# A change to a kernel

A Trainium2 kernel in raw Bass. Each change is traced through the code before it is run; then its result is given, and at the end why.

## The inputs

From the reference program:

~~~python
D_MODEL = 1024
BATCH = 1
SEQ = 1024
DEPTH = 2
N_EVEN = (DEPTH + 1) // 2
N_ODD = DEPTH // 2
MLA_HEADS = 8
MLA_NOPE = 64
MLA_ROPE = 32
MLA_V = 64
MLA_Q_RANK = 256
MLA_KV_RANK = 128
MLA_COLS = MLA_Q_RANK + MLA_KV_RANK + MLA_ROPE
MLA_SCALE = (MLA_NOPE + MLA_ROPE) ** -0.5
Q_BLOCK = 128
GDN_HEADS = 8
GDN_DK = 64
GDN_DV = 64
GDN_CONV = 4
GDN_CHUNK = 64
GDN_QKV = GDN_HEADS * (2 * GDN_DK + GDN_DV)
GDN_COLS = GDN_QKV + 2 * GDN_HEADS + GDN_HEADS * GDN_DV
HY_IN = MLA_COLS + GDN_COLS
HY_MIX = MLA_HEADS * MLA_V + GDN_HEADS * GDN_DV
RET_HEADS = 8
RET_DK = D_MODEL // RET_HEADS
RET_DV = 2 * D_MODEL // RET_HEADS
RET_CHUNK = 128
RET_IN = RET_HEADS * (2 * RET_DK + 2 * RET_DV)
RET_MIX = RET_HEADS * RET_DV
N_GROUPS = 4
EXPERTS_PER_GROUP = 8
N_EXPERTS = N_GROUPS * EXPERTS_PER_GROUP
TOP_K_IN_GROUP = 2
EXPERT_FF = 512
MOE_BLOCK = 128
ROPE_BASE = 10000.0
LN_EPS = 1e-5
RMS_EPS = 1e-6
DEEPNORM_ALPHA = (2.0 * DEPTH) ** 0.25
N_MOD = 6
~~~

The reference program's inputs, by name, type and shape:

~~~text
x: float32 [1, 1024, 1024]
c: float32 [1, 1024]
positions: int32 [1, 1024]
ada_w: float32 [2, 1024, 6144]
ada_b: float32 [2, 6144]
ln_mix_g: float32 [2, 1024]
ln_mix_b: float32 [2, 1024]
ln_ffn_g: float32 [2, 1024]
ln_ffn_b: float32 [2, 1024]
hy_w_in: float32 [1, 1024, 2480]
mla_q_norm: float32 [1, 256]
mla_w_uq: float32 [1, 256, 768]
mla_kv_norm: float32 [1, 128]
mla_w_ukv: float32 [1, 128, 1024]
gdn_conv_w: float32 [1, 4, 1536]
gdn_a_log: float32 [1, 8]
gdn_dt_bias: float32 [1, 8]
gdn_norm: float32 [1, 64]
hy_w_out: float32 [1, 1024, 1024]
ret_w_in: float32 [1, 1024, 6144]
ret_gn_g: float32 [1, 2048]
ret_gn_b: float32 [1, 2048]
ret_w_out: float32 [1, 2048, 1024]
moe_w_group: float32 [2, 1024, 4]
moe_b_group: float32 [2, 4]
moe_w_expert: float32 [2, 1024, 32]
moe_b_expert: float32 [2, 32]
moe_w_gate: float32 [2, 32, 1024, 512]
moe_w_up: float32 [2, 32, 1024, 512]
moe_w_down: float32 [2, 32, 512, 1024]
~~~

## The kernel

This version passes the check below. Parts that the changes do not touch are left out, as marked.

~~~python
import math
from contextlib import ExitStack
import numpy as np
import concourse.bass as bass
from concourse import mybir
from concourse.alu_op_type import AluOpType as ALU
P = 128
D = 1024
T = 1024
NT = T // P
KD = D // P
DEPTH = 2
NMOD = 6
# ... lines 14 to 16 left out
NEG = -1.0e30
HEADS = 8
# ... lines 19 to 27 left out
RDK, RDV = 128, 256
RET_MIX = HEADS * RDV
NG, EPG = 4, 8
NE = NG * EPG
FF = 512
PAIRS = 2 * T
NBLK = PAIRS // P + NE
QUAD = 4
NFREQ = RDK // 2
# ... lines 37 to 39 left out
I32 = mybir.dt.int32
# ... lines 41 to 43 left out
class Chain:
    def __init__(self, eng, sem, base=0):
        self.eng, self.sem, self.base, self.n = eng, sem, base, 0
    def mark(self, ins):
        ins.then_inc(self.sem, 1)
        self.n += 1
    def do(self, ins):
        self.mark(ins)
        self.eng.wait_ge(self.sem, self.base + self.n)
class Program:
# ... lines 54 to 56 left out
        self.stages, self.left, self.cleared = 0, [], []
    def sb(self, ctx, name, shape, dt=F32):
        return ctx.enter_context(self.nc.sbuf_tensor(name, shape, dt))
    def ps(self, ctx, name, shape, dt=F32):
        return ctx.enter_context(self.nc.psum_tensor(name, shape, dt))
    def sems(self, ctx, tag, *names):
        while self.cleared and self.cleared[0][0] < self.stages:
            for h in self.cleared.pop(0)[1]:
                self.nc.release_semaphore(h)
        got = [self.nc.alloc_semaphore(f"{tag}_{n}") for n in names]
        ctx.callback(self.left.extend, got)
        return got
    def columns(self, t):
        return self.hT[:, :, t * P:(t + 1) * P]
    def clear_left(self):
        nums = [h.num for h in self.left]
        if nums:
            self.nc.clear_and_free_semaphores(list(self.left))
# ... lines 75 to 82 left out
def ada_panel(io, v, kk):
    layer, m = v // NMOD, v % NMOD
    return io["ada_w"][layer, kk * P:(kk + 1) * P, m * D:(m + 1) * D]
def constants(g, x):
    nc, io = g.nc, g.io
    k = g.keep
    g.ident = g.sb(k, "ident", [P, P])
    g.ones = g.sb(k, "ones", [P, P])
    g.upto = g.sb(k, "upto", [P, P])
    g.before = g.sb(k, "before", [P, P])
    g.future = g.sb(k, "future", [P, P])
    g.futureT = g.sb(k, "futureT", [P, P])
    g.cos = g.sb(k, "cos", [P, NT, NFREQ])
    g.sin = g.sb(k, "sin", [P, NT, NFREQ])
    g.cols = g.sb(k, "cols", [P, P])
    g.convw = g.sb(k, "convw", [P, CONV, CT])
# ... lines 99 to 106 stand in the diff
        pos = g.sb(ctx, "pos", [P, NT])
        freq = g.sb(ctx, "freq", [P, NFREQ])
        ang = g.sb(ctx, "ang", [P, NT, NFREQ])
        turn = g.sb(ctx, "turn", [P, NT, NFREQ])
        turn_i = g.sb(ctx, "turn_i", [P, NT, NFREQ], I32)
        wada = g.sb(ctx, "wada", [P, FIRST, KD, D])
        part = g.sb(ctx, "part", [P, D])
        pv = g.ps(ctx, "pv", [P, 512])
        pm = g.ps(ctx, "pm", [P, 512])
        (vec_in, pos_in, consts, posf, angs, rope_arg, ropes, turned, colsok, cactok, added, freqs, parts,
         weighed) = g.sems(
            ctx, "c", "vec_in", "pos_in", "consts", "posf", "angs", "rope_arg", "ropes", "turned", "colsok", "cactok",
            "added", "freqs", "parts", "weighed")
        w_in = g.sems(ctx, "c", *[f"w_in{i}" for i in range(FIRST * KD)])
        block = g.stage(ctx)
        @block.sync
        def _(sp):
# ... lines 124 to 132 left out
            for t in range(NT):
                sp.dma_start(g.xin[:, t, :], x[t * P:(t + 1) * P, :]).then_inc(g.x_in, 16)
        @block.gpsimd
        def _(pool):
# ... lines 137 to 143 left out
            ch.mark(pool.affine_select(out=g.ident[:, :], in_=g.ident[:, :], compare_op=ALU.not_equal, fill=1.0,
                                       base=0, pattern=[[-1, P]], channel_multiplier=1))
            ch.mark(pool.affine_select(out=g.upto[:, :], in_=g.ones[:, :], compare_op=ALU.is_ge, fill=0.0,
                                       base=0, pattern=[[1, P]], channel_multiplier=-1))
            ch.mark(pool.affine_select(out=g.before[:, :], in_=g.ones[:, :], compare_op=ALU.is_gt, fill=0.0,
                                       base=0, pattern=[[1, P]], channel_multiplier=-1))
            ch.mark(pool.affine_select(out=g.future[:, :], in_=g.future[:, :], compare_op=ALU.is_ge, fill=NEG,
                                       base=0, pattern=[[1, P]], channel_multiplier=-1))
            ch.do(pool.affine_select(out=g.futureT[:, :], in_=g.futureT[:, :], compare_op=ALU.is_ge, fill=NEG,
                                     base=0, pattern=[[-1, P]], channel_multiplier=1))
# ... lines 154 to 159 stand in the diff
            pe.wait_ge(vec_in, 5 * 16)
            pe.transpose(pv[:, 0:NV + KD + 3], rows[0:NV + KD + 3, :], g.ident[0:NV + KD + 3, 0:NV + KD + 3])\
                .then_inc(turned, 1)
            pe.transpose(pv[:, P:P + CONV * CT], crow[:, :], g.ident[0:CONV * CT, 0:CONV * CT]).then_inc(turned, 1)
# ... lines 164 to 180 left out
        def _(dve):
            dve.wait_ge(turned, 2)
# ... lines 183 to 228 left out
class Turn:
# ... lines 230 to 232 left out
        self.turned, self.act_out, self.dve_out = g.sems(ctx, tag, "turned", "act_out", "dve_out")
        self.shift, self.scale = g.mod[:, layer, 3 * which, :], g.mod[:, layer, 3 * which + 1, :]
    def tensor(self, pe, t, z):
        for half, out in enumerate((self.act_out, self.dve_out)):
            if t:
                pe.wait_ge(out, t)
            for j in range(4):
                kk = 4 * half + j
                mm = pe.transpose(self.pt[half][:, j * P:(j + 1) * P], z[:, kk * P:(kk + 1) * P], self.g.ident[:, :])
            mm.then_inc(self.turned, 1)
    def scalar(self, act, t, out):
        act.wait_ge(self.turned, 2 * t + 1)
        for kk in range(4):
            ins = act.activation(out[:, kk, :], self.pt[0][:, kk * P:(kk + 1) * P], ACT.Identity,
                                 bias=self.shift[:, kk:kk + 1], scale=self.scale[:, kk:kk + 1])
        ins.then_inc(self.act_out, 1)
    def vector(self, dve, t, out):
        dve.wait_ge(self.turned, 2 * t + 2)
        for kk in range(4, 8):
            ins = dve.tensor_scalar(out[:, kk, :], self.pt[1][:, (kk - 4) * P:(kk - 3) * P],
# ... lines 253 to 272 left out
def bc(ap, shape):
    return ap.to_broadcast(list(shape))
class GatedDelta:
    def __init__(self, g, ctx):
        sb = lambda name, shape: g.sb(ctx, "gd_" + name, shape)
# ... lines 278 to 285 left out
def gdn_convolve(g, o, d):
    nc, io = g.nc, g.io
    w_dram = io["hy_w_in"][0].rearrange("(k p) n -> p k n", p=P)
    H = HEADS
# ... lines 290 to 294 left out
        rn = [g.sb(ctx, f"gc_rn{u}", [P, T]) for u in range(2)]
# ... lines 296 to 314 left out
        flat = lambda t: t[:, :, :].rearrange("p t h -> p (t h)")
# ... lines 316 to 499 left out
        b_in, = g.sems(ctx, "hi", "b_in")
        ada_in = g.sems(ctx, "hi", *[f"ada_in{i}" for i in range(KD)])
# ... lines 502 to 682 left out
def attention(g, o):
    nc, io = g.nc, g.io
    NB = T // P
    ITEMS = [(u, i) for u in range(2) for i in range(NB)]
    HALVES = [(n, b) for n, (u, i) in enumerate(ITEMS) for b in range(i // 4 + 1)]
    NI, NH = len(ITEMS), len(HALVES)
# ... lines 689 to 704 left out
        (w_in, krok, staged, kd, qd, kok, qok, scored, maxed, probs, turned, pTok, pv, topd, invd, normed, oTd, oTok) = g.sems(
            ctx, "at", "w_in", "krok", "staged", "kd", "qd", "kok", "qok", "scored", "maxed", "probs", "turned", "pTok",
            "pv", "topd", "invd", "normed", "oTd", "oTok")
# ... lines 708 to 826 left out
def delta_rule(g, o, d):
    nc = g.nc
    H, C, B = HEADS, P, 16
    W = H * GD
    with ExitStack() as ctx:
        sb = lambda name, shape, dt=F32: g.sb(ctx, "dr_" + name, shape, dt)
# ... lines 833 to 837 left out
        LT, AT = ring("LT", 3, [P, H, C]), ring("AT", 3, [P, H, C])
        kdec, v = ring("kdec", 4, [P, H, GD]), ring("v", 3, [P, H, GD])
        U, X, XT = ring("U", 2, [64, B, B]), ring("X", 2, [64, B, B]), ring("XT", 2, [64, B, B])
# ... lines 841 to 850 left out
        bank = [g.ps(ctx, f"dr_b{i}", [P, 512]) for i in range(8)]
# ... lines 852 to 854 left out
        S = dict(zip(names, g.sems(ctx, "dr", *names)))
# ... lines 856 to 861 left out
        tok = lambda c: slice(c * C, (c + 1) * C)
# ... lines 863 to 1311 left out
class ResidualNorm:
    def __init__(self, g, ctx, tag, x_dram, out_dram, layer, gate, gain, bias, NX, NZ, turn):
        self.NX, self.NZ, self.turn = NX, NZ, turn
        self.g, self.x_dram, self.out_dram = g, x_dram, out_dram
        self.gain_row, self.bias_row = gain, bias
        self.gate = g.mod[:, layer, gate, :]
        sb = lambda name, shape: g.sb(ctx, f"{tag}_{name}", shape)
# ... lines 1319 to 1321 left out
        self.diag = sb("diag", [P, KD, P])
# ... lines 1323 to 1329 left out
        self.S = dict(zip(names, g.sems(ctx, tag, *names)))
        self.x_in = g.sems(ctx, tag, *[f"x_in{i}" for i in range(self.NX)])
        self.stored = g.sems(ctx, tag, *[f"stored{i}" for i in range(self.NZ)])
# ... lines 1333 to 1355 left out
        for kk in range(KD):
# ... lines 1357 to 1377 left out
        S, z = self.S, self.z[t % self.NZ]
# ... lines 1379 to 1383 left out
        dve.tensor_tensor(z[:, :], y, self.gate_b[:, :], ALU.mult).then_inc(S["zmul"], 1)
# ... lines 1385 to 1396 left out
        S, r = self.S, self.rstd[:, t:t + 1]
# ... lines 1398 to 1403 left out
        S, z = self.S, self.z[t % self.NZ]
# ... lines 1405 to 1408 left out
    def scalar(self, act):
        S = self.S
        for t in range(NT):
# ... lines 1412 to 1415 left out
            act.activation(z[:, :], z[:, :], ACT.Identity, bias=self.nmr[:, t:t + 1],
                           scale=self.rstd[:, t:t + 1]).then_inc(S["normed"], 1)
            if t:
                self.turn.scalar(act, t - 1, self.g.columns(t - 1))
    def tensor(self, pe, t):
        pe.wait_ge(self.S["done"], t + 1)
        self.turn.tensor(pe, t, self.z[t % self.NZ])
    def pool(self, pool, t):
        S, z = self.S, self.z[t % self.NZ]
# ... lines 1425 to 1428 left out
class Router:
    N = NG + NE
    def __init__(self, g, ctx, tag, layer):
        self.g, self.io, self.layer = g, g.io, layer
        right = lambda name, shape: ctx.enter_context(g.nc.sbuf_tensor(f"{tag}_{name}", shape, F32, side="right"))
        self.w, self.bias = right("w", [P, KD, self.N]), right("bias", [P, self.N])
        self.L = right("L", [P, NT, self.N])
        self.w_in, self.b_in, self.sums, self.copied, self.back, self.done = g.sems(
            ctx, tag, "w_in", "b_in", "sums", "copied", "back", "done")
    def loads(self, sp):
        io, layer = self.io, self.layer
        sp.dma_start(self.bias[:, 0:NG], io["moe_b_group"][layer].partition_broadcast(P)).then_inc(self.b_in, 16)
        sp.dma_start(self.bias[:, NG:self.N], io["moe_b_expert"][layer].partition_broadcast(P)).then_inc(self.b_in, 16)
        with self.g.nc.allow_non_contiguous_dma(reason="the group logits' weights, 16 bytes a row"):
            sp.dma_start(self.w[:, :, 0:NG], io["moe_w_group"][layer].rearrange("(k p) n -> p k n", p=P))\
# ... lines 1444 to 1452 stand in the diff
        mm.then_inc(self.sums, 1)
    def copy_tiles(self, act, n, out, bank, first, last):
        cols = slice(first * P, last * P)
# ... lines 1456 to 1462 stand in the diff
        mm.then_inc(self.back, 1)
    def add_bias(self, dve, bank):
        dve.wait_ge(self.b_in, 32)
        dve.wait_ge(self.back, 3)
        dve.tensor_tensor(self.L[:, :, :], bank[:, 0:NT * self.N].rearrange("p (t n) -> p t n", n=self.N),
                          bc(self.bias[:, :].unsqueeze(1), [P, NT, self.N]), ALU.add).then_inc(self.done, 1)
def mix_out(g, tag, mixT, nk, w, x_dram, out_dram, layer, router):
    nc, io = g.nc, g.io
    with ExitStack() as ctx:
        turn = Turn(g, ctx, f"{tag}t", layer, 1)
        rn = ResidualNorm(g, ctx, tag, x_dram, out_dram, layer, 2, io["ln_mix_g"][layer], io["ln_mix_b"][layer],
                          NX=16 // nk + 1, NZ=16 // nk + 2, turn=turn)
        ws = g.sb(ctx, f"{tag}_w", [P, nk, D])
        py = [g.ps(ctx, f"{tag}_py{i}", [P, D]) for i in range(3)]
        logit_rows = rn.diag[0:router.N, :, :].rearrange("n k p -> n (k p)")
        proj, = g.sems(ctx, tag, "proj")
        w_in = g.sems(ctx, tag, *[f"w_in{i}" for i in range(nk // 4)])
        block = g.stage(ctx)
        wr = w.rearrange("(k p) n -> p k n", p=P)
        @block.sync
        def _(sp):
            for c in range(nk // 4):
                sp.dma_start(ws[:, 4 * c:4 * c + 4, :], wr[:, 4 * c:4 * c + 4, :]).then_inc(w_in[c], 16)
            router.loads(sp)
            rn.traffic(sp)
        @block.tensor
        def _(pe):
            rn.gate_rows(pe, py[2])
            for t in range(NT):
                if t == 2:
                    pe.wait_ge(rn.S["gatec"], 1)
                if t >= 3:
                    pe.wait_ge(rn.S["zmul"], t - 2)
                for kk in range(nk):
                    for half in range(2):
                        if t == 0 and half == 0 and kk % 4 == 0:
                            pe.wait_ge(w_in[kk // 4], 16)
                        mm = pe.matmul(py[t % 3][:, half * 512:(half + 1) * 512], mixT[:, kk, t * P:(t + 1) * P],
                                       ws[:, kk, half * 512:(half + 1) * 512], start=(kk == 0), stop=(kk == nk - 1))
# ... lines 1502 to 1519 stand in the diff
            rn.vector(dve, proj, py)
            router.add_bias(dve, py[0])
        @block.scalar
        def _(act):
# ... lines 1524 to 1532 stand in the diff
                rn.pool(pool, t)
class RetentionWeights:
    def __init__(self, g, ctx):
        self.w = [ctx.enter_context(g.nc.sbuf_tensor(f"ret_w{u}", [P, KD, 2 * RDK + 2 * RDV], F32, side="right"))
                  for u in range(2)]
        self.w_in = g.sems(ctx, "ret", "w_in0", "w_in1")
# ... lines 1539 to 1552 left out
def retention(g, mixT, rw):
# ... lines 1554 to 1559 left out
    with ExitStack() as ctx:
        sb = lambda name, shape, dt=F32: g.sb(ctx, f"ret_{name}", shape, dt)
# ... lines 1562 to 1589 left out
        S = dict(zip(names, g.sems(ctx, "ret", *names)))
        block = g.stage(ctx)
        before = lambda s: max(s, 0)
        after = lambda s: s + 1
# ... lines 1594 to 1672 left out
        def _(act):
# ... lines 1674 to 1680 left out
            def take(s):
# ... lines 1682 to 1686 left out
                for i in range(2):
                    ins = act.activation(qk[s % 2][:, i, :], p_qkv[s % 2][:, i * RDK:(i + 1) * RDK], ACT.Copy,
                                         scale=decay[:, i, h:h + 1])
# ... lines 1690 to 1722 left out
        def _(dve):
# ... lines 1724 to 1745 left out
            def mask(s):
                dve.wait_ge(S["scored"], after(s))
                dve.wait_ge(S["out"], before(s - 1))
                dve.tensor_tensor(scores[s % 2][:, :], p_scores[:, 0:P], g.upto[:, :], ALU.mult)\
                    .then_inc(S["masked"], 1)
            def finish(s):
                h, t, st = s // NT, s % NT, state[s % 2]
# ... lines 1753 to 1762 left out
            def centre(s):
                dve.wait_ge(S["roots"], after(s))
                dve.wait_ge(S["back"], before(s - 3))
                dve.tensor_scalar(z[s % 4][:, :], p_out[:, 0:RDV], mv[s % 2][:, 0:1], rstd[s % 2][:, 0:1],
                                  ALU.subtract, ALU.mult).then_inc(S["norms"], 1)
# ... lines 1768 to 1774 left out
                if 0 <= s - 1 < STEPS:
                    mask(s - 1)
class Routing:
# ... lines 1778 to 1818 stand in the diff
        tokf = sb("tokf", [P, NBLK + QUAD])
        usf = sb("usf", [1, 2])
# ... lines 1821 to 1828 stand in the diff
        def _(sp):
# ... lines 1830 to 1839 stand in the diff
            for c in range(2):
                mm = pe.matmul(pgate[c * 64:c * 64 + 64, :], g.ones[:, 0:64], diag[:, 4 * c:4 * c + 4, :], start=True,
# ... lines 1842 to 1855 stand in the diff
                    mm = pe.matmul(pl[c * 64:c * 64 + 64, s_ * NBLK:(s_ + 1) * NBLK], g.ident[:, s_ * 64:s_ * 64 + 64],
                                   pairf[:, :], start=True, stop=True, skip_group_check=True)
            mm.then_inc(S["dealt"], 1)
        @block.scalar
        def _(act):
            act.wait_ge(S["grp"], 1)
# ... lines 1862 to 1867 stand in the diff
        def _(dve):
            ch = Chain(dve, S["steps"])
# ... lines 1870 to 1905 stand in the diff
            ch.do(dve.reciprocal(gs[:, :], gs[:, :]))
            dve.wait_ge(S["dexp"], 1)
            ts(tw[:, :], ex[:, :], 1.0, None, ALU.add)
# ... lines 1909 to 1978 stand in the diff
        io = g.io
        self.g, self.ctx, self.tag = g, ctx, tag
        self.gu = [g.sb(ctx, f"{tag}_gu{u}", [P, 2, KD, FF]) for u in range(self.AHEAD)]
        self.d = [g.sb(ctx, f"{tag}_d{u}", [P, FF // P, D]) for u in range(2)]
        self.gu_in = g.sems(ctx, tag, *[f"gu_in{u}" for u in range(QUAD)])
        self.d_in = g.sems(ctx, tag, "d_in0", "d_in1")
        self.gate_w = io["moe_w_gate"][layer].rearrange("e (p k) f -> e p k f", p=P)
# ... lines 1986 to 1989 left out
    def load_gu(self, sp, u, e):
        one = lambda ap: ap.rearrange("a p k n -> (a p) k n")
        sp.dma_start(self.gu[u][:, 0, :, :], one(self.gate_w[bass.ds(e, 1)])).then_inc(self.gu_in[u], 16)
        sp.dma_start(self.gu[u][:, 1, :, :], one(self.up_w[bass.ds(e, 1)])).then_inc(self.gu_in[u], 16)
# ... lines 1994 to 2002 left out
def experts(g, tag, r, ew, x_dram, y_dram, layer):
# ... lines 2004 to 2006 left out
    FH, DH = FF // 2, D // 2
    QUADS = NBLK // QUAD
    shift, scale = g.ffn_mod[:, layer, 0, :], g.ffn_mod[:, layer, 1, :]
    ew.last_slot()
    with ExitStack() as ctx:
# ... lines 2012 to 2018 stand in the diff
        hidT = sb("hidT", [P, 2, KF // 2, 2, HALF])
        y = [sb(f"y{u}", [P, 2, DH]) for u in range(2)]
        px = [g.ps(ctx, f"{tag}_px{i}", [P, 512]) for i in range(2)]
# ... lines 2022 to 2030 stand in the diff
        def quad_last(eng):
            return eng.value_load(r.used[0:1, 1:2], min_val=NE // QUAD - 1, max_val=QUADS - 1)
        def reach(eng, sem, value):
# ... lines 2034 to 2036 left out
        full = r.full[:, :].rearrange("a (m u) -> a m u", u=QUAD)
# ... lines 2038 to 2041 left out
        def _(sp):
# ... lines 2043 to 2061 left out
            for u in range(1, QUAD):
                e = sp.value_load(expert[0:1, bass.ds(end, 1), u], min_val=0, max_val=NE - 1)
                load_d(end, u, e)
        @block.gpsimd
        def _(pool):
            tk = r.token[:, :].rearrange("p (m u) -> p m u", u=QUAD)
            def gather(m, u, col):
                k, b = turns(m, u, 0)
# ... lines 2070 to 2076 stand in the diff
                                        bounds_check=T - 1, oob_is_err=False)\
                    .then_inc(pairs["x_in"][b], 16)
            yd = y_dram.rearrange("r (c n) -> (r c) n", c=2)
            dest = r.dest[:, :, :].rearrange("p s (m u) -> p m u s", u=QUAD)
            def scatter(m, u, dst):
                k, b = turns(m, u, 0)
                pool.wait_ge(S["ya"], m * QUAD + (u + 1))
                pool.wait_ge(S["yb"], m * QUAD + (u + 1))
                reach(pool, pairs["stored"][b], k * 32)
                pool.tensor_copy(didx[b][:, :], dst).then_inc(pairs["didxd"][b], 1)
                pool.wait_ge(pairs["didxd"][b], k + 1)
                pool.sem_inc(S["asked"], 1)
                for s in range(2):
# ... lines 2090 to 2099 stand in the diff
                    gather(m, u, tk[:, bass.ds(m, 1), u])
                    scatter(m - 1, u, dest[:, bass.ds(m - 1, 1), u, :].rearrange("p a s -> p (a s)"))
            end = quad_last(pool)
            gather(end + 1, 0, tk[:, bass.ds(end + 1, 1), 0])
            for u in range(QUAD):
                scatter(end, u, dest[:, bass.ds(end, 1), u, :].rearrange("p a s -> p (a s)"))
        @block.tensor
        def _(pe):
            def turn(m, u):
                k, b = turns(m, u, 0)
                pe.wait_ge(pairs["x_in"][b], k * 16 + 16)
                for half in range(2):
# ... lines 2112 to 2115 left out
                    mm.then_inc(S["xt_b"] if half else S["xt_a"], 1)
# ... lines 2117 to 2150 left out
                    pe.sem_inc(S["down_b"], 1)
# ... lines 2152 to 2161 left out
                    pe.sem_inc(S["gu_b"], 1)
# ... lines 2163 to 2217 left out
            act.sem_inc(S["left"], 1)
# ... lines 2219 to 2263 left out
def combine(g, tag, r, y_dram, x_dram, out_dram, layer, ahead=None):
    nc, io = g.nc, g.io
    NR, NB = 4, 3
    with ExitStack() as ctx:
        sb = lambda name, shape: g.sb(ctx, f"{tag}_{name}", shape)
# ... lines 2269 to 2276 left out
        py = [g.ps(ctx, f"{tag}_py{i}", [P, D]) for i in range(NB)]
        turn = Turn(g, ctx, f"{tag}t", layer + 1, 0) if ahead else None
        names = "vec_in weighed summed stat moments rooted rstdd nmrd normed gained done".split()
        S = dict(zip(names, g.sems(ctx, tag, *names)))
        r_in = g.sems(ctx, tag, *[f"r_in{b}" for b in range(NR)])
        stored = g.sems(ctx, tag, *[f"stored{b}" for b in range(NR)])
# ... lines 2283 to 2318 left out
        def _(dve):
# ... lines 2320 to 2324 left out
            for n in range(NT + 3):
# ... lines 2326 to 2342 left out
                if 0 <= n - 2 < NT:
# ... lines 2344 to 2347 left out
                    dve.tensor_tensor(z[t % NR][:, :], z[t % NR][:, :], gain_b[:, :], ALU.mult).then_inc(S["gained"], 1)
# ... lines 2349 to 2351 left out
        def _(act):
            for n in range(NT + 3):
# ... lines 2354 to 2356 left out
                if 1 <= n <= NT:
                    t = n - 1
                    act.wait_ge(S["nmrd"], t + 1)
                    if t >= NR:
                        act.wait_ge(stored[t % NR], 16 * (t // NR))
                        if turn:
                            act.wait_ge(turn.turned, 2 * (t - NR + 1))
                    act.activation(z[t % NR][:, :], py[t % NB][:, :], ACT.Identity, bias=nmr[:, t:t + 1],
                                   scale=rstd[:, t:t + 1]).then_inc(S["normed"], 1)
# ... lines 2366 to 2368 left out
        def _(pool):
            pool.wait_ge(S["vec_in"], 32)
            for t in range(NT):
                pool.wait_ge(S["gained"], t + 1)
                pool.tensor_tensor(z[t % NR][:, :], z[t % NR][:, :], bias_b[:, :], ALU.add).then_inc(S["done"], 1)
                pool.wait_ge(S["done"], t + 1)
                pool.dma_start(out_dram[t * P:(t + 1) * P, :], z[t % NR][:, :]).then_inc(stored[t % NR], 16)
            for b in range(NR):
                pool.wait_ge(stored[b], 16 * (NT // NR))
def moe(g, tag, x_dram, out_dram, layer, turned, router, following=None):
    with ExitStack() as ctx:
# ... lines 2380 to 2386 stand in the diff
        combine(g, f"{tag}c", r, g.y_dram, x_dram, out_dram, layer, ahead)
    return ahead
def turned_rows(g, ctx, tag):
    g.hT = ctx.enter_context(g.nc.sbuf_tensor(f"hT_{tag}", [P, KD, T], F32, side="right"))
def build(nc, io, out):
# ... lines 2392 to 2399 left out
    with g.keep:
# ... lines 2401 to 2403 left out
        g.x_in, = g.sems(xctx, "m0", "x_all")
        constants(g, x)
        with ExitStack() as mixer:
# ... lines 2407 to 2419 left out
            router = Router(g, ffn0, "f0l", 0)
            mix_out(g, "mo0", o.mixT, KD, io["hy_w_out"][0], x, x1, 0, router)
        ahead = moe(g, "f0", x1, x2, 0, ffn0, router, retention_ahead)
        with ExitStack() as mixer:
# ... lines 2424 to 2427 left out
            router = Router(g, ffn1, "f1l", 1)
# ... lines 2429 to 2436 left out
def kernel(**inputs):
# ... lines 2438 to 2443 left out
    for name in _INS:
        a = _np.ascontiguousarray(inputs[name])
        arrays[f"in_{name}_dram"] = a
        io[name] = nc.dram_tensor(f"in_{name}_dram", a.shape, _mybir.dt.from_np(a.dtype), kind="ExternalInput").ap()
# ... lines 2448 to 2451 left out
~~~

## The check

Each version is built for the chip and then run in the instruction-level simulator with its race detector on. The run must end, and the outputs must be finite and agree with the reference within bounds. A version can fail by a data race, a semaphore race, a deadlock, NaN or inf, wrong values, a read of memory that it has not written, or a refusal by the build. The simulator fills memory that was never written with NaN and refuses most reads of bytes that still belong to an earlier tile. The race detector takes semaphore waits and drains, with what follows from them, as order. Queue order serves between TensorE's matmuls and transposes, except in the row-tile case below; on another engine it does not order a compute instruction's write after an earlier compute instruction's read, whatever the distance. It also counts as data races, when nothing orders them, two engines on one PSUM bank and 32-partition quadrant, reads included; two matmuls from different row tiles of one tiling mode into one bank and quadrant; and two Pool instructions in which different Q7 cores both read or both write the same 16 partitions, the cores being counted from each operand's start partition. A wait on an engine's compute instruction covers its earlier compute instructions. Most reads of SBUF or PSUM bytes last written under another tensor's name are refused, padding included.

## Change 1, to the kernel above

~~~diff
--- before.py
+++ after.py
@@ -99,8 +99,14 @@
     g.mod = g.sb(k, "mod", [P, DEPTH, NMOD, KD])
     g.ffn_mod = g.sb(k, "ffn_mod", [P, DEPTH, 2, KD])
     g.cact = g.sb(k, "cact", [P, KD])
+    g.iota = g.sb(k, "iota", [P, P])
+    g.tok = g.sb(k, "tok", [P, 2, NT])
+    g.low_half = g.sb(k, "low_half", [P, 1])
     NV = DEPTH * NMOD * KD
     with ExitStack() as ctx:
+        iota_i = g.sb(ctx, "iota_i", [P, P], I32)
+        tok_i = g.sb(ctx, "tok_i", [P, NT], I32)
+        counted, = g.sems(ctx, "c", "counted")
         rows = g.sb(ctx, "rows", [P, P])
         crow = g.sb(ctx, "crow", [CONV * CT, P])
         pos_i = g.sb(ctx, "pos_i", [P, NT], I32)
@@ -154,6 +160,13 @@
             inv = 1.0 / (np.float32(10000.0) ** (np.arange(NFREQ, dtype=np.float32) / np.float32(NFREQ)))
             for i in range(NFREQ):
                 pool.memset(freq[:, i:i + 1], float(inv[i])).then_inc(freqs, 1)
+            ch = Chain(pool, counted)
+            ch.mark(pool.iota(iota_i[:, :], [[1, P]], base=0, channel_multiplier=0))
+            ch.do(pool.iota(tok_i[:, :], [[P, NT]], base=1, channel_multiplier=1))
+            ch.mark(pool.tensor_copy(g.iota[:, :], iota_i[:, :]))
+            ch.do(pool.tensor_copy(g.tok[:, 0, :], tok_i[:, :]))
+            ch.mark(pool.tensor_scalar(g.tok[:, 1, :], g.tok[:, 0, :], float(T), None, ALU.add))
+            ch.do(pool.tensor_scalar(g.low_half[:, :], g.tok[:, 0, 0:1], P // 2 + 0.5, None, ALU.is_gt))
         @block.tensor
         def _(pe):
             pe.wait_ge(consts, 9)
@@ -1444,9 +1457,11 @@
                 .then_inc(self.w_in, 16)
             sp.dma_start(self.w[:, :, NG:self.N], io["moe_w_expert"][layer].rearrange("(k p) n -> p k n", p=P))\
                 .then_inc(self.w_in, 16)
-    def sum_tiles(self, pe, bank, first, last):
+    def sum_tiles(self, pe, bank, first, last, turn):
         if first == 0:
             pe.wait_ge(self.w_in, 32)
+        pe.wait_ge(turn.act_out, last)
+        pe.wait_ge(turn.dve_out, last)
         cols = slice(first * P, last * P)
         for kk in range(KD):
             mm = pe.matmul(bank[0:self.N, cols], self.w[:, kk, :], self.g.hT[:, kk, cols], start=(kk == 0), stop=(kk == KD - 1))
@@ -1456,7 +1471,7 @@
         act.wait_ge(self.sums, n)
         act.copy(out[:, cols], bank[0:self.N, cols]).then_inc(self.copied, 1)
     def turn_tiles(self, pe, n, bank, rows, first, last):
-        pe.wait_ge(self.copied, n)
+        pe.wait_ge(self.copied, min(n, 3))
         for t in range(first, last):
             mm = pe.transpose(bank[:, t * self.N:(t + 1) * self.N], rows[:, t * P:(t + 1) * P],
                               self.g.ident[0:self.N, 0:self.N])
@@ -1502,18 +1517,16 @@
                 mm.then_inc(proj, 1)
                 if t:
                     rn.tensor(pe, t - 1)
-            pe.wait_ge(rn.turn.act_out, NT - 1)
-            pe.wait_ge(rn.turn.dve_out, NT - 1)
+            pe.wait_ge(rn.S["zmul"], NT - 2)
+            router.sum_tiles(pe, py[2], 0, 4, rn.turn)
+            router.sum_tiles(pe, py[2], 4, NT - 2, rn.turn)
+            rn.tensor(pe, NT - 1)
+            router.sum_tiles(pe, py[2], NT - 2, NT - 1, rn.turn)
             pe.wait_ge(rn.S["zmul"], NT - 1)
-            router.sum_tiles(pe, py[2], 0, 4)
-            router.sum_tiles(pe, py[2], 4, NT - 1)
             router.turn_tiles(pe, 1, py[0], logit_rows, 0, 4)
-            router.turn_tiles(pe, 2, py[0], logit_rows, 4, NT - 1)
-            rn.tensor(pe, NT - 1)
-            pe.wait_ge(rn.turn.act_out, NT)
-            pe.wait_ge(rn.turn.dve_out, NT)
-            router.sum_tiles(pe, py[2], NT - 1, NT)
-            router.turn_tiles(pe, 3, py[0], logit_rows, NT - 1, NT)
+            router.turn_tiles(pe, 2, py[0], logit_rows, 4, NT - 2)
+            router.sum_tiles(pe, py[2], NT - 1, NT, rn.turn)
+            router.turn_tiles(pe, 4, py[0], logit_rows, NT - 2, NT)
         @block.vector
         def _(dve):
             rn.gate_diag(dve)
@@ -1524,9 +1537,9 @@
             rn.gate_copy(act, py[2])
             rn.scalar(act)
             router.copy_tiles(act, 1, logit_rows, py[2], 0, 4)
-            router.copy_tiles(act, 2, logit_rows, py[2], 4, NT - 1)
+            router.copy_tiles(act, 2, logit_rows, py[2], 4, NT - 2)
             rn.turn.scalar(act, NT - 1, g.columns(NT - 1))
-            router.copy_tiles(act, 3, logit_rows, py[2], NT - 1, NT)
+            router.copy_tiles(act, 4, logit_rows, py[2], NT - 2, NT)
         @block.gpsimd
         def _(pool):
             for t in range(NT):
@@ -1778,41 +1791,43 @@
     def __init__(self, g, ctx, tag):
         self.weight = g.sb(ctx, f"{tag}_weight", [P, NT, 2])
         self.gate = g.sb(ctx, f"{tag}_gate", [P, D // 2])
+        self.xg = [g.sb(ctx, f"{tag}_xg{u}", [P, D]) for u in range(2)]
+        self.x_in = g.sems(ctx, tag, "x_in0", "x_in1")
         self.dest = g.sb(ctx, f"{tag}_dest", [P, 2, NBLK], I32)
         self.token = g.sb(ctx, f"{tag}_token", [P, NBLK + QUAD], I32)
         self.full = g.sb(ctx, f"{tag}_full", [1, NBLK], I32)
         self.expert = g.sb(ctx, f"{tag}_expert", [1, NBLK], I32)
         self.used = g.sb(ctx, f"{tag}_used", [1, 2], I32)
-def route(g, tag, r, layer, ew, L):
+def route(g, tag, r, layer, ew, L, x_dram):
     nc, io = g.nc, g.io
-    NR = NG + NE
     BIG = 99.0
+    NH = 4
     with ExitStack() as ctx:
         sb = lambda name, shape, dt=F32: g.sb(ctx, f"{tag}_{name}", shape, dt)
-        iota_i = sb("iota_i", [P, P], I32)
-        tok_i = sb("tok_i", [P, NT], I32)
-        iota = sb("iota", [P, P])
-        tok = sb("tok", [P, 2, NT])
-        low_half = sb("low_half", [P, 1])
-        slot = sb("slot", [P, NT, 2], I32)
+        iota, tok = g.iota, g.tok
+        slot = sb("slot", [P, 2, NT], I32)
         pairf = sb("pairf", [P, NBLK])
         diag = sb("diag", [P, KD, P])
-        gm, gs, gi, m1, m2, i1, i2, ex, tw = (sb(n, [P, NT]) for n in "gm gs gi m1 m2 i1 i2 ex tw".split())
+        gm, gs, gi, m1, m2, ex, tw = (sb(n, [P, NT]) for n in "gm gs gi m1 m2 ex tw".split())
+        first = sb("first", [P, 2, NT])
         t4, g1h = sb("t4", [P, NT, NG]), sb("g1h", [P, NT, NG])
         t32 = sb("t32", [P, NT, NG, EPG])
         es, t8 = sb("es", [P, NT, EPG]), sb("t8", [P, NT, EPG])
-        O = [sb(f"O{i}", [P, NT, NE]) for i in range(2)]
-        C = sb("C", [P, NT, NE])
-        Cp = sb("Cp", [P, NT + 1, NE])
-        cnt, nb, cum, zero, more = (sb(n, [P, NE]) for n in "cnt nb cum zero more".split())
-        rsel, far, eid = (sb(n, [P, NT, 2]) for n in "rsel far eid".split())
+        O = sb("O", [P, 2, NT, NE])
+        C = sb("C", [P, NE, NT + 1])
+        Cp = sb("Cp", [P, NE, NT + 1])
+        later = sb("later", [P, NE, NT + 1])
+        slot0 = sb("slot0", [P, NE])
+        nb_i = sb("nb_i", [P, NE], I32)
+        nb, cum, zero, more = (sb(n, [P, NE]) for n in "nb cum zero more".split())
+        eid, rsel = sb("eid", [P, 2, NT]), sb("rsel", [P, 2, NT])
         rank = sb("rank", [P, NT, NE])
-        st = sb("st", [P, NT, NE])
-        slotf = sb("slotf", [P, NT, 2])
-        lo_i, hi_i = sb("lo_i", [P, NT, 2], I32), sb("hi_i", [P, NT, 2], I32)
-        lo, hi = sb("lo", [P, NT, 2]), sb("hi", [P, NT, 2])
-        A = [sb(f"A{i}", [P, P]) for i in range(2)]
-        B = [sb(f"B{i}", [P, NBLK]) for i in range(2)]
+        st = sb("st", [P, 2, NT, NE])
+        lo_i, hi_i = sb("lo_i", [P, 2, NT], I32), sb("hi_i", [P, 2, NT], I32)
+        lo, hi = sb("lo", [P, 2, NT]), sb("hi", [P, 2, NT])
+        A = [sb(f"A{i}", [P, P]) for i in range(NH)]
+        B = sb("B", [P, 2, NT, NBLK])
+        pairT = sb("pairT", [NBLK, P])
         NX = NBLK - NE
         be = sb("be", [1, NX, NE])
         bes = sb("bes", [1, NBLK])
@@ -1821,8 +1836,9 @@
         pl = g.ps(ctx, f"{tag}_pl", [P, 512])
         pr = g.ps(ctx, f"{tag}_pr", [P, 512])
         pk = g.ps(ctx, f"{tag}_pk", [P, 512])
+        pkT = g.ps(ctx, f"{tag}_pkT", [NBLK, P])
         pgate = g.ps(ctx, f"{tag}_pgate", [P, 512])
-        names = "iotas steps grp gexp diff dexp onehot ranked hit placed paired dealt diagd gated gatec".split()
+        names = "zeroed steps grp gexp diff dexp onehot ranked hit placed copied turned tokens paired dealt diagd gated gatec blanked".split()
         S = dict(zip(names, g.sems(ctx, tag, *names)))
         block = g.stage(ctx)
         @block.sync
@@ -1830,10 +1846,19 @@
             ew.first_loads(sp)
         @block.gpsimd
         def _(pool):
-            pool.iota(iota_i[:, :], [[1, P]], base=0, channel_multiplier=0).then_inc(S["iotas"], 1)
-            pool.iota(tok_i[:, :], [[P, NT]], base=1, channel_multiplier=1).then_inc(S["iotas"], 1)
-            pool.tensor_tensor(diag[:, :, :], bc(g.ident[:, :].unsqueeze(1), [P, KD, P]),
-                               bc(g.mod[:, layer, 5, :].unsqueeze(2), [P, KD, P]), ALU.mult).then_inc(S["diagd"], 1)
+            pool.memset(zero[:, :], 0.0).then_inc(S["zeroed"], 1)
+            pool.memset(C[:, :, 0], 0.0).then_inc(S["zeroed"], 1)
+            pool.memset(later[:, :, :], 1.0).then_inc(S["zeroed"], 1)
+            pool.wait_ge(S["zeroed"], 3)
+            pool.memset(later[:, :, 0:1], 0.0).then_inc(S["zeroed"], 1)
+            pool.memset(tokf[:, :], float(4 * PAIRS)).then_inc(S["zeroed"], 1)
+            pool.tensor_scalar(slot0[:, :], iota[:, 0:NE], float(P), float(P * (NE - 1)), ALU.mult, ALU.subtract)                .then_inc(S["zeroed"], 1)
+            pool.wait_ge(S["blanked"], 2)
+            pool.wait_ge(S["tokens"], 1)
+            for b in range(2):
+                pool.indirect_dma_start(out=r.xg[b][:, :], out_offset=None, in_=x_dram,
+                                        in_offset=bass.IndirectOffsetOnAxis(ap=r.token[:, b:b + 1], axis=0),
+                                        bounds_check=T - 1, oob_is_err=False).then_inc(r.x_in[b], 16)
         @block.tensor
         def _(pe):
             pe.wait_ge(S["diagd"], 1)
@@ -1842,14 +1867,16 @@
                                stop=True, skip_group_check=True)
             mm.then_inc(S["gated"], 1)
             pe.wait_ge(S["onehot"], 1)
-            pe.matmul(pr[:, 0:NT * NE], g.before[:, :], C[:, :, :], start=True, stop=False)
-            pe.matmul(pr[:, 0:NT * NE], g.ones[:, :], Cp[:, 0:NT, :], start=False, stop=True)
-            pe.matmul(pr[:, NT * NE:(NT + 1) * NE], g.ones[:, :], Cp[:, NT, :], start=True, stop=True)\
+            pe.matmul(pr[:, 0:NT * NE], g.before[:, :], C[:, :, 1:NT + 1], start=True, stop=False)
+            pe.matmul(pr[:, 0:NT * NE], g.ones[:, :], Cp[:, :, 0:NT], start=False, stop=True)
+            pe.matmul(pr[:, NT * NE:(NT + 1) * NE], g.ones[:, :], Cp[:, :, NT], start=True, stop=True)\
                 .then_inc(S["ranked"], 1)
             for n in range(2 * NT):
-                pe.wait_ge(S["hit"], 2 * n + 2)
-                pe.matmul(pk[:, 0:NBLK], A[n % 2][:, :], B[n % 2][:, :], start=(n == 0), stop=(n == 2 * NT - 1))\
+                pe.wait_ge(S["hit"], n + 2)
+                pe.matmul(pkT[:, :], B[:, n % 2, n // 2, :], A[n % NH][:, :], start=(n == 0), stop=(n == 2 * NT - 1))\
                     .then_inc(S["placed"], 1)
+            pe.wait_ge(S["copied"], 1)
+            pe.transpose(pk[:, 0:NBLK], pairT[:, :], g.ident[0:NBLK, 0:NBLK]).then_inc(S["turned"], 1)
             pe.wait_ge(S["paired"], 1)
             for s_ in range(2):
                 for c in range(2):
@@ -1862,6 +1889,11 @@
             act.activation(t4[:, :, :], t4[:, :, :], ACT.Exp).then_inc(S["gexp"], 1)
             act.wait_ge(S["diff"], 1)
             act.activation(ex[:, :], ex[:, :], ACT.Exp).then_inc(S["dexp"], 1)
+            for b in range(2):
+                act.activation(r.xg[b][:, :], bc(g.ones[:, 0:1], [P, D]), ACT.Copy, scale=0.0).then_inc(S["blanked"], 1)
+            for kk in range(KD):
+                ins = act.activation(diag[:, kk, :], g.ident[:, :], ACT.Copy, scale=g.mod[:, layer, 5, kk:kk + 1])
+            ins.then_inc(S["diagd"], 1)
             act.wait_ge(S["gated"], 1)
             act.copy(r.gate[:, :], pgate[:, :]).then_inc(S["gatec"], 1)
         @block.vector
@@ -1870,36 +1902,36 @@
             tt = lambda out, a, b, op: ch.do(dve.tensor_tensor(out, a, b, op))
             ts = lambda out, a, s1, s2, op0, op1=None: ch.do(
                 dve.tensor_scalar(out, a, s1, s2, op0, op1) if op1 is not None else dve.tensor_scalar(out, a, s1, s2, op0))
+            stt = lambda out, a, s1, b, op0, op1: ch.do(
+                dve.scalar_tensor_tensor(out=out, in0=a, scalar=s1, in1=b, op0=op0, op1=op1))
             red = lambda out, a, op: ch.do(dve.tensor_reduce(out, a, AX.X, op))
             c3 = lambda ap, n: bc(ap.unsqueeze(2), [P, NT, n])
+            flat = lambda ap: ap.rearrange("p a t -> p (a t)")
             def first_of(idx, v, top, n, t):
                 tt(t, v, c3(top, n), ALU.is_lt)
-                ch.do(dve.scalar_tensor_tensor(out=t, in0=t, scalar=BIG, in1=bc(iota[:, 0:n].unsqueeze(1), [P, NT, n]),
-                                               op0=ALU.mult, op1=ALU.add))
+                stt(t, t, BIG, bc(iota[:, 0:n].unsqueeze(1), [P, NT, n]), ALU.mult, ALU.add)
                 red(idx, t, ALU.min)
-            dve.wait_ge(S["iotas"], 2)
-            ch.do(dve.tensor_copy(iota[:, :], iota_i[:, :]))
-            ch.do(dve.tensor_copy(tok[:, 0, :], tok_i[:, :]))
-            ts(tok[:, 1, :], tok[:, 0, :], float(T), None, ALU.add)
-            ts(low_half[:, :], tok[:, 0, 0:1], P // 2 + 0.5, None, ALU.is_gt)
-            ch.do(dve.memset(zero[:, :], 0.0))
-            ch.do(dve.memset(Cp[:, 0, :], 0.0))
             G = L[:, :, 0:NG]
-            E = L[:, :, NG:NR].rearrange("p t (g e) -> p t g e", e=EPG)
+            E = L[:, :, NG:NG + NE].rearrange("p t (g e) -> p t g e", e=EPG)
             red(gm[:, :], G, ALU.max)
             first_of(gi[:, :], G, gm[:, :], NG, g1h[:, :, :])
             dve.tensor_tensor(t4[:, :, :], G, c3(gm[:, :], NG), ALU.subtract).then_inc(S["grp"], 1)
             tt(g1h[:, :, :], bc(iota[:, 0:NG].unsqueeze(1), [P, NT, NG]), c3(gi[:, :], NG), ALU.is_equal)
-            for q in range(NG):
-                tt(t32[:, :, q, :], E[:, :, q, :], bc(g1h[:, :, q:q + 1], [P, NT, EPG]), ALU.mult)
+            tt(t32[:, :, :, :], E, bc(g1h[:, :, :].unsqueeze(3), [P, NT, NG, EPG]), ALU.mult)
             red(es[:, :, :], t32[:, :, :, :].rearrange("p t g e -> p t e g"), ALU.add)
             red(m1[:, :], es[:, :, :], ALU.max)
-            first_of(i1[:, :], es[:, :, :], m1[:, :], EPG, t8[:, :, :])
-            tt(t8[:, :, :], bc(iota[:, 0:EPG].unsqueeze(1), [P, NT, EPG]), c3(i1[:, :], EPG), ALU.is_equal)
-            ch.do(dve.scalar_tensor_tensor(out=es[:, :, :], in0=t8[:, :, :], scalar=NEG, in1=es[:, :, :],
-                                           op0=ALU.mult, op1=ALU.add))
+            first_of(first[:, 0, :], es[:, :, :], m1[:, :], EPG, t8[:, :, :])
+            tt(t8[:, :, :], bc(iota[:, 0:EPG].unsqueeze(1), [P, NT, EPG]), c3(first[:, 0, :], EPG), ALU.is_equal)
+            stt(es[:, :, :], t8[:, :, :], NEG, es[:, :, :], ALU.mult, ALU.add)
             red(m2[:, :], es[:, :, :], ALU.max)
-            first_of(i2[:, :], es[:, :, :], m2[:, :], EPG, t8[:, :, :])
+            first_of(first[:, 1, :], es[:, :, :], m2[:, :], EPG, t8[:, :, :])
+            stt(eid[:, :, :], bc(gi[:, :].unsqueeze(1), [P, 2, NT]), float(EPG), first[:, :, :], ALU.mult, ALU.add)
+            tt(O[:, :, :, :].rearrange("p k t e -> p (k t) e"), bc(iota[:, 0:NE].unsqueeze(1), [P, 2 * NT, NE]),
+               bc(flat(eid[:, :, :]).unsqueeze(2), [P, 2 * NT, NE]), ALU.is_equal)
+            dve.wait_ge(S["zeroed"], 6)
+            tt(C[:, :, 1:NT + 1].rearrange("p e t -> p t e"), O[:, 0, :, :], O[:, 1, :, :], ALU.add)
+            ch.do(dve.tensor_tensor_scan(flat(Cp[:, :, :]), flat(later[:, :, :]), flat(C[:, :, :]), 0.0, ALU.mult, ALU.add))
+            dve.sem_inc(S["onehot"], 1)
             dve.tensor_tensor(ex[:, :], m2[:, :], m1[:, :], ALU.subtract).then_inc(S["diff"], 1)
             dve.wait_ge(S["gexp"], 1)
             red(gs[:, :], t4[:, :, :], ALU.add)
@@ -1909,70 +1941,53 @@
             ch.do(dve.reciprocal(tw[:, :], tw[:, :]))
             tt(r.weight[:, :, 0], gs[:, :], tw[:, :], ALU.mult)
             tt(r.weight[:, :, 1], r.weight[:, :, 0], ex[:, :], ALU.mult)
-            for k, idx in enumerate((i1, i2)):
-                ch.do(dve.scalar_tensor_tensor(out=idx[:, :], in0=gi[:, :], scalar=float(EPG), in1=idx[:, :],
-                                               op0=ALU.mult, op1=ALU.add))
-                ch.do(dve.tensor_copy(eid[:, :, k], idx[:, :]))
-                tt(O[k][:, :, :], bc(iota[:, 0:NE].unsqueeze(1), [P, NT, NE]), c3(idx[:, :], NE), ALU.is_equal)
-            tt(C[:, :, :], O[0][:, :, :], O[1][:, :, :], ALU.add)
-            for t in range(NT):
-                tt(Cp[:, t + 1, :], Cp[:, t, :], C[:, t, :], ALU.add)
-            dve.sem_inc(S["onehot"], 1)
             dve.wait_ge(S["ranked"], 1)
-            ch.do(dve.tensor_copy(rank[:, :, :].rearrange("p t e -> p (t e)"), pr[:, 0:NT * NE]))
-            ch.do(dve.tensor_copy(cnt[:, :], pr[:, NT * NE:(NT + 1) * NE]))
-            ts(nb[:, :], cnt[:, :], P + 0.5, None, ALU.is_gt)
-            for m in range(2, T // P):
-                ch.do(dve.scalar_tensor_tensor(out=nb[:, :], in0=cnt[:, :], scalar=m * P + 0.5, in1=nb[:, :],
-                                               op0=ALU.is_gt, op1=ALU.add))
+            ts(nb_i[:, :], pr[:, NT * NE:(NT + 1) * NE], 1.0, -1.0, ALU.max, ALU.add)
+            ts(nb_i[:, :], nb_i[:, :], 7, None, ALU.arith_shift_right)
+            ch.do(dve.tensor_copy(nb[:, :], nb_i[:, :]))
             ch.do(dve.tensor_tensor_scan(cum[:, :], nb[:, :], zero[:, :], 0.0, ALU.add, ALU.add))
             tt(more[:, :], cum[:, :], nb[:, :], ALU.subtract)
-            tt(more[:, :], more[:, :], iota[:, 0:NE], ALU.subtract)
-            ts(more[:, :], more[:, :], float(NE - 1), float(P), ALU.add, ALU.mult)
-            for k in range(2):
-                tt(st[:, :, :], rank[:, :, :], O[k][:, :, :], ALU.mult)
-                red(rsel[:, :, k], st[:, :, :], ALU.add)
-                tt(st[:, :, :], bc(more[:, :].unsqueeze(1), [P, NT, NE]), O[k][:, :, :], ALU.mult)
-                red(far[:, :, k], st[:, :, :], ALU.add)
-            ts(slotf[:, :, :], rsel[:, :, :], P - 0.5, None, ALU.is_gt)
-            tt(far[:, :, :], far[:, :, :], slotf[:, :, :], ALU.mult)
-            tt(rsel[:, :, :], rsel[:, :, :], far[:, :, :], ALU.add)
-            ch.do(dve.scalar_tensor_tensor(out=slotf[:, :, :], in0=eid[:, :, :], scalar=float(P), in1=rsel[:, :, :],
-                                           op0=ALU.mult, op1=ALU.add))
-            ch.do(dve.tensor_copy(slot[:, :, :], slotf[:, :, :]))
+            stt(more[:, :], more[:, :], float(P), slot0[:, :], ALU.mult, ALU.subtract)
+            ranks = pr[:, 0:NT * NE].rearrange("p (e t) -> p t e", t=NT)
+            stt(rank[:, :, :], ranks, P - 0.5, bc(more[:, :].unsqueeze(1), [P, NT, NE]), ALU.is_gt, ALU.mult)
+            tt(rank[:, :, :], ranks, rank[:, :, :], ALU.add)
+            tt(st[:, :, :, :], O[:, :, :, :], bc(rank[:, :, :].unsqueeze(1), [P, 2, NT, NE]), ALU.mult)
+            red(flat(rsel[:, :, :]), st[:, :, :, :].rearrange("p k t e -> p (k t) e"), ALU.add)
+            stt(slot[:, :, :], eid[:, :, :], float(P), rsel[:, :, :], ALU.mult, ALU.add)
             ts(lo_i[:, :, :], slot[:, :, :], P - 1, None, ALU.bitwise_and)
             ts(hi_i[:, :, :], slot[:, :, :], 7, None, ALU.arith_shift_right)
             ch.do(dve.tensor_copy(lo[:, :, :], lo_i[:, :, :]))
             ch.do(dve.tensor_copy(hi[:, :, :], hi_i[:, :, :]))
+            dve.tensor_tensor(B[:, :, :, :].rearrange("p k t n -> p (k t) n"), bc(iota[:, 0:NBLK].unsqueeze(1), [P, 2 * NT, NBLK]),
+                              bc(flat(hi[:, :, :]).unsqueeze(2), [P, 2 * NT, NBLK]), ALU.is_equal).then_inc(S["hit"], 1)
             for n in range(2 * NT):
                 t, k = n // 2, n % 2
-                if n >= 2:
-                    dve.wait_ge(S["placed"], n - 1)
-                dve.tensor_scalar(A[n % 2][:, :], iota[:, :], lo[:, t, k:k + 1], tok[:, k, t:t + 1], ALU.is_equal,
+                if n >= NH:
+                    dve.wait_ge(S["placed"], n - NH + 1)
+                dve.tensor_scalar(A[n % NH][:, :], iota[:, :], lo[:, k, t:t + 1], tok[:, k, t:t + 1], ALU.is_equal,
                                   ALU.mult).then_inc(S["hit"], 1)
-                dve.tensor_scalar(B[n % 2][:, :], iota[:, 0:NBLK], hi[:, t, k:k + 1], None, ALU.is_equal)\
-                    .then_inc(S["hit"], 1)
             tt(be[:, :, :], bc(iota[0:1, 0:NX].unsqueeze(2), [1, NX, NE]), bc(cum[0:1, :].unsqueeze(1), [1, NX, NE]),
                ALU.is_ge)
+            dve.wait_ge(S["placed"], 2 * NT)
+            dve.tensor_copy(pairT[:, :], pkT[:, :]).then_inc(S["copied"], 1)
+            red(bes[:, NE:NBLK], be[:, :, :], ALU.add)
+            dve.wait_ge(S["turned"], 1)
+            ts(pairf[:, :], pk[:, 0:NBLK], 0.5, float(4 * PAIRS), ALU.is_lt, ALU.mult)
+            dve.scalar_tensor_tensor(out=pairf[:, :], in0=pk[:, 0:NBLK], scalar=-1.0, in1=pairf[:, :],
+                                     op0=ALU.add, op1=ALU.add).then_inc(S["paired"], 1)
+            dve.wait_ge(S["paired"], 1)
+            ts(tokf[:, 0:NBLK], pairf[:, :], T - 0.5, float(-T), ALU.is_gt, ALU.mult)
+            tt(tokf[:, 0:NBLK], tokf[:, 0:NBLK], pairf[:, :], ALU.add)
+            dve.tensor_copy(r.token[:, :], tokf[:, :]).then_inc(S["tokens"], 1)
+            ts(r.full[:, :], pk[64:65, 0:NBLK], 0.5, None, ALU.is_gt)
             ch.do(dve.tensor_copy(bes[:, 0:NE], iota[0:1, 0:NE]))
-            red(bes[:, NE:NBLK], be[:, :, :], ALU.add)
             ts(bes[:, NE:NBLK], bes[:, NE:NBLK], float(NE - 1), None, ALU.min)
             ch.do(dve.tensor_copy(r.expert[:, :], bes[:, :]))
             for i in range(2):
                 ts(usf[:, i:i + 1], cum[0:1, NE - 1:NE], 1.0 / QUAD, NE / QUAD + 0.375 - i, ALU.mult, ALU.add)
             ch.do(dve.tensor_copy(r.used[:, :], usf[:, :]))
-            dve.wait_ge(S["placed"], 2 * NT)
-            ts(r.full[:, :], pk[64:65, 0:NBLK], 0.5, None, ALU.is_gt)
-            ts(pairf[:, :], pk[:, 0:NBLK], 0.5, float(4 * PAIRS), ALU.is_lt, ALU.mult)
-            dve.scalar_tensor_tensor(out=pairf[:, :], in0=pk[:, 0:NBLK], scalar=-1.0, in1=pairf[:, :],
-                                     op0=ALU.add, op1=ALU.add).then_inc(S["paired"], 1)
-            dve.wait_ge(S["paired"], 1)
-            ch.do(dve.memset(tokf[:, :], float(4 * PAIRS)))
-            ts(tokf[:, 0:NBLK], pairf[:, :], T - 0.5, float(-T), ALU.is_gt, ALU.mult)
-            tt(tokf[:, 0:NBLK], tokf[:, 0:NBLK], pairf[:, :], ALU.add)
-            ch.do(dve.tensor_copy(r.token[:, :], tokf[:, :]))
             dve.wait_ge(S["dealt"], 1)
-            ts(r.dest[:, :, :].rearrange("p s n -> p (s n)"), pl[:, 0:2 * NBLK], 2.0, low_half[:, 0:1], ALU.mult, ALU.add)
+            ts(r.dest[:, :, :].rearrange("p s n -> p (s n)"), pl[:, 0:2 * NBLK], 2.0, g.low_half[:, 0:1], ALU.mult, ALU.add)
 class ExpertWeights:
     AHEAD = 3
     def __init__(self, g, ctx, tag, layer):
@@ -2012,7 +2027,7 @@
         sb = lambda name, shape, dt=F32: g.sb(ctx, f"{tag}_{name}", shape, dt)
         idx = [sb(f"idx{u}", [P, 1], I32) for u in range(2)]
         didx = [sb(f"didx{u}", [P, 2], I32) for u in range(2)]
-        xg = [sb(f"xg{u}", [P, D]) for u in range(2)]
+        xg = r.xg
         xT = [sb(f"xT{u}", [P, KD, P]) for u in range(2)]
         hs = [sb(f"hs{s}", [P, FH]) for s in range(2)]
         hid = [sb(f"hid{s}", [P, FH]) for s in range(2)]
@@ -2022,9 +2037,10 @@
         pgu = [g.ps(ctx, f"{tag}_pgu{s}", [P, 512]) for s in range(2)]
         ph = g.ps(ctx, f"{tag}_ph", [P, 512])
         pd = [g.ps(ctx, f"{tag}_pd{s}", [P, 512]) for s in range(2)]
-        names = "xt_a xt_b xa xd gu_a gu_b silu_a silu_b hid_a hid_b ht hTd down_a down_b ya yb asked left blanked".split()
+        names = "xt_a xt_b xa xd gu_a gu_b silu_a silu_b hid_a hid_b ht hTd down_a down_b ya yb asked left".split()
         S = dict(zip(names, g.sems(ctx, tag, *names)))
-        pairs = {n: g.sems(ctx, tag, n + "0", n + "1") for n in "idxd didxd x_in stored".split()}
+        pairs = {n: g.sems(ctx, tag, n + "0", n + "1") for n in "idxd didxd stored".split()}
+        pairs["x_in"] = r.x_in
         block = g.stage(ctx)
         def quads_used(eng):
             return eng.value_load(r.used[0:1, 0:1], min_val=NE // QUAD, max_val=QUADS)
@@ -2070,7 +2086,7 @@
                 reach(pool, pairs["x_in"][b], k * 16)
                 reach(pool, S["xt_b"], m * QUAD + (u - 1))
                 pool.tensor_copy(idx[b][:, :], col).then_inc(pairs["idxd"][b], 1)
-                pool.wait_ge(pairs["idxd"][b], k + 1)
+                pool.wait_ge(pairs["idxd"][b], k)
                 pool.sem_inc(S["asked"], 1)
                 pool.indirect_dma_start(out=xg[b][:, :], out_offset=None, in_=x_dram,
                                         in_offset=bass.IndirectOffsetOnAxis(ap=idx[b][:, :], axis=0),
@@ -2090,10 +2106,7 @@
                     pool.indirect_dma_start(out=yd, out_offset=bass.IndirectOffsetOnAxis(ap=didx[b][:, s:s + 1], axis=0),
                                             in_=y[b][:, s, :], in_offset=None, bounds_check=2 * PAIRS - 1, oob_is_err=False)\
                         .then_inc(pairs["stored"][b], 16)
-            for b in range(2):
-                pool.memset(xg[b][:, :], 0.0).then_inc(S["blanked"], 1)
-            pool.wait_ge(S["blanked"], 2)
-            for u in range(QUAD):
+            for u in range(2, QUAD):
                 gather(0, u, tk[:, 0:1, u])
             with pool.Fori(1, quads_used(pool)) as m:
                 for u in range(QUAD):
@@ -2380,7 +2393,7 @@
         r = Routing(g, ctx, tag)
         with ExitStack() as ectx:
             ew = ExpertWeights(g, ectx, f"{tag}w", layer)
-            route(g, f"{tag}r", r, layer, ew, router.L)
+            route(g, f"{tag}r", r, layer, ew, router.L, x_dram)
             turned.close()
             experts(g, f"{tag}e", r, ew, x_dram, g.y_dram, layer)
         ahead = following() if following else None
~~~

### Trace

1. Hunks in order.
 - constants: `iota`, `tok`, `low_half` in `g.keep`; int scratch; sem `counted`; six Pool ops.
 - Router: `sum_tiles` waits `act_out` and `dve_out`; `turn_tiles` waits `copied` at `min(n, 3)`.
 - mix_out: PE order changed. Sums are 0-4, 4-6, 6-7, 7-8 in `py[2]`; copies are 0-4, 4-6, 6-8.
 - Routing: `xg`, `x_in` move in. route: layouts `[P,2,NT]`, `C`, `Cp`, `later`, bank `pkT`, sems `zeroed`, `copied`, `turned`, `tokens`, `blanked`; two gathers; `diag` on ACT.
 - experts: `xg = r.xg`, `idxd` threshold `k`, gathers from u=2. moe passes `x_dram`.

2. constants. `ch.do` on the second iota waits `counted` 2, covering both int tiles. The copies end at 4, before `tok[:, 0]` is read; the last two ops end at 6. All are Pool on SBUF. Row 64 of `low_half` has tok 65 > 64.5, so 1. Closed by the waits of `ch.do`.

3. mix_out, may `py[2]` be reused at the first sum? Tile 5 is the last in `py[2]` (5 % 3 = 2). `pe.wait_ge(rn.S["zmul"], NT - 2)` is 6, so tiles 0 to 5 have been read. `py[0]` held tile 6; `zmul` 7 precedes `turn_tiles` 1. Both close.

4. mix_out, do the sums read finished columns? Sum 1 waits `act_out` and `dve_out` at 4, sum 2 at 6. PE has turned tiles 0 to 6, and ACT turns tile 5 in loop trip 6, so 6 is reachable. `rn.tensor(pe, 7)` waits `done` 8 and both outs at 7; ACT passes 7 in trip 7. Sum 3 waits 7, sum 4 waits 8, given by `rn.turn.scalar(act, NT - 1, ...)` after copy 2. Copy 2 needs only `sums` 2. No cycle.

5. Counts: `sums` rises to 4, and the last copy waits 4. The copies are labelled 1, 2, 4 but there are three increments, so `min(4, 3)` = 3 is the right threshold; `back` gets 3, as `add_bias` waits.

6. mix_out banks. `py[2]` is [P, 1024] fp32, two banks: columns 0-511 and 512-1023. Sum 1 writes 0-511. Sum 2 writes 512-767. Sum 3, `sum_tiles(pe, py[2], NT - 2, NT - 1, ...)`, writes 768-895. Sum 4 writes 896-1023. Sums 2, 3 and 4 are all in the second bank, rows 0-35, quadrants 0 and 1.
 ACT copy 2 reads `bank[0:self.N, 512:768]` in that same bank after `act.wait_ge(self.sums, 2)`. Is it ordered with sum 3?

7. PE between sum 2 and sum 3: `done` 8, `act_out` 7, `dve_out` 7, then the same out values again. On ACT, trip 7 issues the normalisation of tile 7 and `turn.scalar(6)` (`act_out` 7), leaves the loop, then runs copy 1 and copy 2. `done` 8 descends from that normalisation, also before copy 2. So every ACT event that PE has waited on precedes copy 2. The first PE wait on `copied` is in `turn_tiles` 1, after sum 3, and asks only 1; `copied` 2 comes in `turn_tiles` 2. In the other direction, copy 2 waits `sums` 2, reached before sum 3 starts. Nothing orders copy 2's read against sum 3's write. The old code put `turn_tiles(pe, 2, ...)`, with `copied` 2, before the next sum in that bank. The Trainium skill's PSUM page says two engines on one bank and quadrant collide even at disjoint columns, so 512-767 against 768-895 is no excuse. This suspicion stands.

8. Sum 4 follows `copied` 2 and precedes `sums` 4, which copy 4 awaits; it is ordered. Copy 1 is in the other bank and sums 2 to 4 never touch that one.

9. route scan and ranks. `later[..., 0]` is 0 and `C[..., 0]` is 0, so `Cp[e,0]` = 0 and `Cp[e,t+1]` is the running sum; `zeroed` 6 covers all six Pool writes. Block count: count 1024 gives 1023 >> 7 = 7, count 128 gives 0, count 0 gives 0. `more` = 128(cum-nb) - (128e - 3968), the old value. Closed.

10. route placing. B gives `hit` 1 and A n gives n+2; PE waits n+2. A slot reuse at n=4 waits `placed` 1; at n=15, `placed` 12, the matmul n=11 on the same slot 3. `pkT` [48,128] is copied, then turned to `pk` [128,48] behind `copied`. `diagd` precedes PE's first matmul and depends only on DVE's `diff`, which needs no PE result. Five PSUM tensors are used; whether the builder aligns the narrow `pkT` to a bank is not printed.

11. Space in route, bytes: weights 131072, `hT` 32768, router 2448, kept about 9000, Routing about 11290, scratch about 24250. The sum is about 210830 against about 212,800. It fits among printed tensors, with little left; unprinted kept tensors could matter.

12. Gathers. ACT blanks `xg` (`blanked` 2), `tokens` 1 covers `r.token`, and `x_in` gets 16 each. In experts gather(0,2) has k=1, waits `x_in` 16, and `idxd` reaches 1 = k. Closed. `asked` loses two increments; no wait on it is printed.

13. Weighing. Step 7 is met first, in the first mix_out, and its missing edge is missing on every schedule. Alignment, space and `asked` are only possible. The forecast is a PSUM bank race between ACT's second copy and PE's third sum.

Verdict before the run: it fails with a data race (chance of passing: 6 in 100).

### Result

The version failed with a data race.

~~~text
PsumBankConflict: PSUM bank conflict (core 0): Activation READ(mo0_py2) and the earlier PE WRITE(mo0_py2) both use PSUM bank 7, partitions 0-31, and nothing orders them: the earlier instruction is PE instruction #3325 and engine Activation is only synchronized with PE instructions through #3311.
Prior Instruction I-7203 :  PE Matmult out=[dt.float32@mo0_py2_set+768:[[1024, 36], [1, 128]]] in=[dt.float32@hT_ffn0_set+5888:[[8192, 128], [1, 128]], dt.float32@f0l_w_set+180:[[288, 128], [1, 36]]] start_tensor_calc=False stop_tensor_calc=False tile_size=(128, 64) tile_position=(0, 0) 
Current Instruction I-7509 : ACT TensorCopy wait:S[f0l_sums]>=2 out=[dt.float32@mo0_diag_set+512:[[1024, 36], [1, 256]]] in=[dt.float32@mo0_py2_set+512:[[1024, 36], [1, 256]]]  update:S[f0l_copied]++1
~~~

## Trying a fix

Step 7 found this fault. The earlier PE write at `mo0_py2_set+768` is sum 3; the ACT read at `+512`, waiting `f0l_sums` 2, is copy 2. Bank 7 is their shared one. PE must wait for `copied` 2 before sum 3.

~~~diff
--- before.py
+++ after.py
@@ -1522,4 +1522,5 @@
             router.sum_tiles(pe, py[2], 4, NT - 2, rn.turn)
             rn.tensor(pe, NT - 1)
+            pe.wait_ge(router.copied, 2)
             router.sum_tiles(pe, py[2], NT - 2, NT - 1, rn.turn)
             pe.wait_ge(rn.S["zmul"], NT - 1)
~~~

Copy 2 now ends before sum 3 writes its bank, in both calls of `mix_out`. It needs only `sums` 2 and the end of the ACT loop, whose turns of tile 6 PE has already issued, so no cycle arises. No count or space total changes. What remains is what this fault may hide in `route` and `experts`: any waiters on `asked`, the placing of `pkT` and the tight space. The build passed, which weighs against the last two. Chance of passing: 83 in 100.

The patched version passed the check.

The run confirms that PE's wait for `copied` 2 closes the race with no deadlock; the patched version was not run on a chip. The patch cures the fault and gives up the overlap of sum 3 with ACT's copies 1 and 2. "PE must wait for `copied` 2 before sum 3" is too strong: the two accesses need an order, and a wait of copy 2 for `sums` 3 would give one as well; that was not tried. That the ACT loop can end before this wait rests in part on its left-out lines, and the run bears it out.

## Why change 1 failed

The message and the Trainium skill's PSUM page give the deciding rule: two engines on one bank and quadrant collide even at disjoint columns. Before the change, `turn_tiles(pe, 2, ...)` stood ahead of the next sum into that bank and supplied the wait. By that page a chip on which the two accesses met in time would raise `PSUM_COLLISION` and could return wrong data; not run.

The trace in hindsight. The forecast was right. Steps 6 and 7 decided it and hold: one gave the shared bank, the other the missing wait.

Recounted and holding: the sum columns, `copied` 3 and the slot reuse at n=15 on `placed` 12.

Step 10's doubt about the narrow `pkT`, step 11's about unprinted kept tensors and step 12's about `asked` are settled for this check, since the patched version keeps all three and passes. Step 12 rested on left-out lines for the value k=1 from `turns`, step 4 for when `dve_out` rises, and step 7 for what raises `done`; the message bears out step 7's result. No second fault showed.

To carry over. When a matmul is moved ahead of the wait that followed another engine's read, list the PSUM bank and quadrant of that read and of the moved write, disjoint columns included, and find a wait that still orders the two.
